# A change to a kernel

A Trainium2 kernel in raw Bass. Each change is traced through the code before it is run; then its result is given, and at the end why.

## The inputs

From the reference program:

~~~python
D_MODEL = 1024
BATCH = 1
SEQ = 256
DEPTH = 1
MIX_WIDTH = D_MODEL
DN_HEADS = 4
DN_HEAD_DIM = MIX_WIDTH // 2 // DN_HEADS
DN_WIDTH = DN_HEADS * DN_HEAD_DIM
CONV_WIDTH = 4
CHUNK = 64
POOL_WINDOWS = (2, 4, 8, 16)
POOL_GROUPS = len(POOL_WINDOWS)
POOL_WIDTH = MIX_WIDTH - DN_WIDTH
POOL_GROUP_DIM = POOL_WIDTH // POOL_GROUPS
IN_WIDTH = 4 * DN_WIDTH + 2 * DN_HEADS + POOL_WIDTH
PEER_HEADS = 8
N_KEYS = 128
N_EXPERTS = N_KEYS * N_KEYS
PEER_QUERY_DIM = 256
PEER_HALF = PEER_QUERY_DIM // 2
PEER_TOPK = 16
PEER_TOKEN_BLOCK = 128
EPS = 1e-6
PLE_DIM = 256
MOBA_HEADS = 8
MOBA_HEAD_DIM = D_MODEL // 16
MOBA_WIDTH = MOBA_HEADS * MOBA_HEAD_DIM
MOBA_BLOCK = 256
MOBA_TOPK = 3
MOBA_Q_CHUNK = 64
RET_HEADS = 4
RET_HEAD_DIM = D_MODEL // 8
RET_WIDTH = RET_HEADS * RET_HEAD_DIM
RET_CHUNK = 256
MIX_WIDTH_2 = MOBA_WIDTH + RET_WIDTH
IN_PROJ_WIDTH = 3 * MOBA_WIDTH + 4 * RET_WIDTH
SEQ_PAD_MULTIPLE = 256
D_FF = 2816
CONV_WIDTH_2 = 3
RMS_EPS = 1e-6
GN_EPS = 1e-5
def setup_inputs(seed=0):
    out = dict(first_inputs(seed))
    for name, value in second_inputs(seed + 1).items():
        if name != "x":
            out[name + "_2"] = value
    return out
def setup_inputs(seed=0):
    import zlib
    import numpy as np
    out = dict(_drawn_inputs(seed))
    spreads = {}
    factors = {'dn_norm_w': 3.133,
     'attn_norm_2': 3.216,
     'ret_norm_2': 7.194,
     'ffn_norm_2': 11.895,
     'conv_b_2': 31.267,
     'ple_norm_2': 200.0,
     'final_norm_2': 23.887,
     'p_2': 8.0,
     'w_ple_2': 8.0,
     'w_ple_gate_2': 8.0}
    for name, (base, spread) in spreads.items():
        noise = np.random.default_rng([zlib.crc32(name.encode()), seed]).standard_normal(out[name].shape)
        drawn = base * np.exp(spread * noise) if base else spread * noise
        out[name] = __import__('jax').numpy.asarray(drawn.astype(out[name].dtype))
    for name, factor in factors.items():
        out[name] = (out[name] * factor).astype(out[name].dtype)
    return out
~~~

## The kernel

This version passes the check below. Parts that the changes do not touch are left out, as marked.

~~~python
import concourse.bass as bass
from concourse import mybir
from contextlib import ExitStack
import numpy as np
F32 = mybir.dt.float32
F32R = mybir.dt.float32r
BF16 = mybir.dt.bfloat16
U32 = mybir.dt.uint32
ALU = mybir.AluOpType
ACT = mybir.ActivationFunctionType
AX = mybir.AxisListType
P = 128
T = 256
TB = T // P
D = 1024
KT = D // P
# ... lines 17 to 19 left out
PG = 4
NH = 8
TOPK = 16
NEG = -3.0e38
# ... lines 24 to 34 stand in the diff
N_PROJ1 = 20
W_OUT1 = W_PROJ1 + N_PROJ1
W_QUERY = W_OUT1 + KT
N_QUERY = 2 * NH
W_EXP = W_QUERY + N_QUERY
N_EXP = P
W_UP = W_EXP + N_EXP
# ... lines 42 to 52 left out
LEAD = 3
assert N_TILES % 4 == 0
CV = {}
_c = 0
for _n, _w in (("norm_mix", KT), ("conv", 48), ("dn_norm", 1), ("pool_scale", PG), ("norm_ffn", KT), ("norm_mid", KT),
               ("attn_norm", KT), ("ret_norm", RH), ("ffn_norm", KT), ("conv2", 3 * FF), ("conv2_b", FF),
               ("ple_norm", KT), ("final_norm", KT)):
# ... lines 60 to 72 stand in the diff
    ctx = ExitStack()
    with ctx:
        s = {n: ctx.enter_context(nc.semaphore("s_" + n)) for n in SEMS}
        top = [-(-nc.sbuf_base // 32) * 32]
        slab = ctx.enter_context(nc.sbuf_tensor("slab", [P, (nc.sbuf_bytes_remaining - 64) // 4], F32))
        def place(name, shape, dt=F32, at=None):
            size = int(np.prod(shape)) * (2 if dt == BF16 else 4)
            size = -(-size // 32) * 32
            if at is None:
                at, top[0] = top[0], top[0] + size
            else:
                at[0], at = at[0] + size, at[0]
            return nc.alloc_sbuf_tensor_at(name, [P] + list(shape), dt, offset=at)
# ... lines 86 to 90 left out
        ident = place("ident", [P])
# ... lines 92 to 94 left out
        small = top[0]
        x = place("x", [KT, T])
        pf = place("pf", [2, T])
        aux_end = top[0]
# ... lines 99 to 110 stand in the diff
        end = top[0]
        assert end <= nc.sbuf_usable_end, end
        a = [arena]
        h32 = place("h32", [KT, T], at=a)
        sq = place("sq", [KT, T], at=a)
# ... lines 116 to 144 left out
        X = place("X", I8, at=a)
# ... lines 146 to 158 left out
        gw_hi = place("gw_hi", [KT, 8], F32R, at=a)
        gw_lo = place("gw_lo", [KT, 8], F32R, at=a)
# ... lines 161 to 165 left out
        for n, w in (("ba", 16), ("beta", 8), ("nbeta", 8), ("t1", 8), ("t2", 8), ("e", 8), ("l", 8), ("ea", 4),
                     ("g", 8), ("gc", 8), ("egc", 4), ("bg", 4), ("kd", 4),
                     ("qk_ms", 16), ("qk_r", 16), ("o_ms", 8), ("o_r", 8)):
            col[n] = tok[:, c:c + w]
            c += w
        a = [common]
# ... lines 172 to 194 stand in the diff
        rgs = place("rgs", [RH, T], at=a)
        vv = place("vv", [TB, D], at=a)
        cs2 = place("cs2", [RH * 3 * P + 3 * P], at=a)
# ... lines 198 to 211 left out
        mix2 = place("mix2", [KT, T], at=a)
        fu = place("fu", [2, T], at=a)
        fg = place("fg", [2, T], at=a)
        gs = place("gs", [KT, T], at=a)
        pt = place("pt", [2, T], at=a)
# ... lines 217 to 227 stand in the diff
            return ap.unsqueeze(2).to_broadcast([P, ap.shape[1], n])
        def m3(ap, n):
            return ap.unsqueeze(1).to_broadcast([P, n, ap.shape[1]])
# ... lines 231 to 234 left out
        def _(sp):
# ... lines 236 to 240 left out
            with sp.Fori(1, N_TILES // 4) as i:
                for p in range(2):
                    sp.wait_ge(s["w_hi"], i * 4 + (2 * p - 2))
                    sp.wait_ge(s["w_lo"], i * 4 + (2 * p - 2))
                    sp.dma_start(raw[:, p, :], wts[bass.ds(i * 2 + p, 1), :, :].rearrange("a p n -> p (a n)"))\
                      .then_inc(rs[p], 16)
            for q in range(4):
                sp.wait_ge(s["norm_h"], 24 + q + 1)
# ... lines 249 to 251 left out
        def _(pl):
            pl.dma_start(ident[:, :], c1[:, 11 * P + PG * T:12 * P + PG * T]).then_inc(s["ident_in"], 16)
            pl.dma_start(gw[:, :, :], gate_w).then_inc(s["gate_w_in"], 16)
# ... lines 255 to 268 stand in the diff
        def split_hi(act, u, j, quad=None):
            if quad is None:
                if u >= N_TILES:
                    return
                act.wait_ge((s["raw0"], s["raw1"])[j // 2], 16 * (u // 4 + 1))
                if u >= RING:
                    act.wait_ge(s["w_used"], u - RING + 1)
            else:
                act.wait_ge((s["raw0"], s["raw1"])[j // 2], quad * 16 + 16)
                act.wait_ge(s["w_used"], quad * 4 + (j - RING + 1))
            nc.scalar.activation(whi[:, j, :], raw_tile(j // 2, j % 2), ACT.Copy).then_inc(s["w_hi"], 1)
        def split_lo(dve, u, j, quad=None):
            if quad is None:
                if u >= N_TILES:
                    return
                dve.wait_ge(s["w_hi"], u + 1)
                if u >= RING:
                    dve.wait_ge(s["w_used"], u - RING + 1)
            else:
                dve.wait_ge(s["w_hi"], quad * 4 + (j + 1))
                dve.wait_ge(s["w_used"], quad * 4 + (j - RING + 1))
            nc.vector.tensor_tensor(wlo[:, j, :], raw_tile(j // 2, j % 2), whi[:, j, :].bitcast(F32),
                                    ALU.subtract).then_inc(s["w_lo"], 1)
# ... lines 292 to 349 left out
                nc.vector.tensor_tensor(sq[:, 0, :], sq[:, 0, :], sq[:, 1, :], ALU.add).then_inc(s["sq_sum"], 1)
# ... lines 351 to 370 left out
        def norm_dve(dve, ch, i, first=1):
# ... lines 372 to 378 left out
                    nc.vector.tensor_copy(pair(x, q), accumulated(q)).then_inc(s["x_got"], 1)
# ... lines 380 to 421 left out
        def _(pe):
            tm = nc.tensor.matmul
# ... lines 424 to 542 left out
            for h in range(DH):
                o = bank(6, P, base=h * T + P)
                tm(o, S1[:, h, :], qd[:, h, :], start=True, stop=False)
                tm(o, Wv[:, DH + h, :], attnT[:, DH + h, :], start=False, stop=True).then_inc(s["o_ps"], 1)
# ... lines 547 to 560 left out
            for n in range(KT):
                pe.wait_ge(s["w_lo"], W_OUT1 + n + 1)
                if n >= 2:
                    pe.wait_ge(s["evac"], W_OUT1 + n - 1)
                gemm_tile(pe, n % RING, bank(n % 2, T), 1 if n == 0 else None)
            def seed(*banks):
                for b0 in banks:
                    m = tm(bank(4 + b0, 512), ident[:, :], x[:, 2 * b0:2 * b0 + 2, :],
                           start=True, stop=False, skip_group_check=True)
                return m
            seed(0, 1)
            square_sum(pe, 1)
# ... lines 573 to 579 stand in the diff
                           start=True, stop=True)
                m.then_inc(s["sc_ps"], 1)
            for j in range(4):
                pe.wait_ge(s["w_lo"], W_QUERY + j + 1)
                pe.wait_ge(s["evac"], W_QUERY + j - 1)
                gemm_tile(pe, j, bank(j % 2, T), 2 if j == 0 else None)
                if j >= 1:
                    pe.wait_ge(s["evac"], W_QUERY + j)
                    if j >= 3:
                        pe.wait_ge(s["scores"], j - 2)
                    scores(j - 1, kk[:, j - 1, :])
            with pe.Fori(1, N_QUERY // 4) as i:
                for j in range(4):
                    pe.wait_ge(s["w_lo"], i * 4 + (W_QUERY + j + 1))
                    pe.wait_ge(s["evac"], i * 4 + (W_QUERY + j - 1))
                    gemm_tile(pe, j, bank(j % 2, T))
                    pe.wait_ge(s["evac"], i * 4 + (W_QUERY + j))
                    pe.wait_ge(s["scores"], i * 4 + (j - 2))
                    scores((j - 1) % 4, kk[:, bass.ds(i * 4 + (j - 1), 1), :].rearrange("p a n -> p (a n)"))
            pe.wait_ge(s["evac"], W_EXP)
            pe.wait_ge(s["scores"], N_QUERY - 2)
            scores(3, kk[:, N_QUERY - 1, :])
            def hidden(j, r):
                gemm_tile(pe, j, bank(r, T))
            for n in range(4):
                pe.wait_ge(s["w_lo"], W_EXP + n + 1)
# ... lines 606 to 680 stand in the diff
                if k % 2 == 0:
                    pe.wait_ge(s["operand"], 4 * 3 + k // 2 + 1)
                j = u % 4
                for tb in range(TB):
                    for half in range(2):
                        m = products(bank(2 * tb + half, 512), ahi[:, k, tb * P:(tb + 1) * P],
                                     alo[:, k, tb * P:(tb + 1) * P], whi[:, j, half * 512:(half + 1) * 512],
                                     wlo[:, j, half * 512:(half + 1) * 512], k == 0, k == KT - 1)
                m.then_inc(s["w_used"], 1)
                if k == 3:
                    pe.wait_ge(s["x_got"], 4)
# ... lines 692 to 694 left out
            for n in range(N_QK2):
                pe.wait_ge(s["w_lo"], W_QK2 + n + 1)
# ... lines 697 to 705 left out
            def att_scores(h):
                r0, jt = MD * (h % 2), h // 2
                rows_ = slice(r0, r0 + MD)
                if h >= 2:
                    pe.wait_ge(s["s_max"], h - 1)
# ... lines 711 to 812 left out
        def _(act):
# ... lines 814 to 898 left out
            for j in range(4):
                hi_for(W_QUERY + j)
                act.wait_ge(s["w_used"], W_QUERY + j + 1)
                A(qs[:, j, :], bank(j % 2, T), ACT.Copy).then_inc(s["evac"], 1)
                if j:
                    act.wait_ge(s["sc_ps"], j)
                    A(sc[:, :, j - 1, :], bank(2 + (j - 1) % 2, T).rearrange("p (b n) -> p b n", b=TB), ACT.Copy)\
                        .then_inc(s["scores"], 1)
            with act.Fori(1, N_QUERY // 4) as i:
                for j in range(4):
                    split_hi(act, None, (j + LEAD) % 4, i + (W_QUERY // 4 + (1 if j + LEAD >= 4 else 0)))
                    act.wait_ge(s["w_used"], i * 4 + (W_QUERY + j + 1))
                    act.wait_ge(s["sc_ps"], i * 4 + (j - 3))
                    A(qs[:, j, :], bank(j % 2, T), ACT.Copy).then_inc(s["evac"], 1)
                    act.wait_ge(s["sc_ps"], i * 4 + j)
                    A(sc[:, :, bass.ds(i * 4 + (j - 1), 1), :].rearrange("p b a n -> p b (a n)"),
# ... lines 915 to 975 stand in the diff
                squares(act, 2, q)
            hi_for(W_V2)
# ... lines 978 to 989 left out
            act.wait_ge(s["w_used"], W_QK2)
            act.wait_ge(s["scale_ok"], 1)
# ... lines 992 to 997 left out
            def att_pt(h):
# ... lines 999 to 1001 left out
                A(pT[:, h % 2, :], bank(4 + h % 2, 3 * P), ACT.Copy).then_inc(s["pt_sb"], 1)
            def att_exp(h):
                act.wait_ge(s["s_max"], h + 1)
# ... lines 1005 to 1067 left out
        def _(dve):
# ... lines 1069 to 1076 left out
            def lo_for(u):
                split_lo(dve, u + LEAD, (u + LEAD) % 4)
# ... lines 1079 to 1081 left out
            V.tensor_tensor(gw_lo[:, :, :], gw[:, :, :], gw_hi[:, :, :].bitcast(F32), ALU.subtract).then_inc(s["gw_lo"], 1)
# ... lines 1083 to 1093 left out
                    V.tensor_copy(ba[0:8, :], bank(3, T, base=T)[0:8, :]).then_inc(s["ba_sb"], 1)
# ... lines 1095 to 1162 left out
            for l in range(1, 7):
# ... lines 1164 to 1181 left out
                if l == 5:
                    V.tensor_tensor(pa[:, :, PAD:], pa[:, :, PAD:], pp[:, :, PAD:], ALU.subtract).then_inc(s["pooled"], 1)
            dve.wait_ge(s["vn_ps"], 1)
            dve.wait_ge(s["w_sb"], 2)
            V.tensor_tensor(of(Wv, 1), of(Wv, 1), i4(4)[:, 0:DH, :], ALU.subtract).then_inc(s["vn_sb"], 1)
# ... lines 1187 to 1189 left out
            V.tensor_scalar(col["o_ms"], bank(2, NI), 1.0 / P, EPS, ALU.mult, ALU.add).then_inc(s["o_ms"], 1)
            dve.wait_ge(s["o_sqrt"], 1)
            V.reciprocal(col["o_r"], col["o_r"]).then_inc(s["o_rn"], 1)
# ... lines 1193 to 1201 left out
            for n in range(KT):
                u = W_OUT1 + n
                lo_for(u)
                dve.wait_ge(s["w_used"], u + 1)
                V.tensor_tensor(x[:, n, :], x[:, n, :], bank(n % 2, T), ALU.add).then_inc(s["evac"], 1)
# ... lines 1207 to 1367 stand in the diff
                for k in (2 * q, 2 * q + 1):
                    m = V.tensor_scalar(h32[:, k, :], bank(4, T, base=k * T), wm[:, k:k + 1], None, ALU.mult)
                m.then_inc(s["norm_h"], 1)
# ... lines 1371 to 1376 left out
            for q in range(4):
                V.tensor_copy(pair(x, q), accumulated(q)).then_inc(s["x_got"], 1)
            for u in range(W_V2 + 1, W_V2 + 4):
                lo_for(u)
            def norm_inverse(i):
                dve.wait_ge(s["ssq"], i + 1)
                V.tensor_scalar(rms[:, :], bank(6, TB), 1.0 / D, EPS, ALU.mult, ALU.add).then_inc(s["norm_ms"], 1)
                dve.wait_ge(s["norm_sqrt"], i + 1)
                V.reciprocal(rms[:, :], rstd[:, :]).then_inc(s["norm_r"], 1)
                dve.wait_ge(s["norm_r"], i + 1)
# ... lines 1387 to 1389 left out
            dve.wait_ge(s["norm_bc"], 3)
            dve.wait_ge(s["x_got"], 4)
            ch(V.tensor_copy(r_row[:, :], bank(7, T)))
            for q in range(4):
# ... lines 1394 to 1396 left out
                m.then_inc(s["norm_h"], 1)
# ... lines 1398 to 1404 left out
            V.tensor_tensor(r_row[:, :], r_row[:, :], bank(7, T), ALU.mult).then_inc(s["scale_ok"], 1)
# ... lines 1406 to 1432 left out
                V.tensor_scalar(mx[:, h, 2:4], mx[:, h, 0:2], -(MD ** -0.5), None, ALU.mult).then_inc(s["s_max"], 1)
# ... lines 1434 to 1463 left out
            V.tensor_tensor(ro[:, :, :], ro[:, :, :], b3(rst[:, 2, :], P), ALU.mult).then_inc(s["r_norm"], 1)
# ... lines 1465 to 1509 left out
            for n in range(KT):
# ... lines 1511 to 1513 left out
                V.tensor_tensor(x[:, n, :], x[:, n, :], gs[:, n, :], ALU.add).then_inc(s["ple_add"], 1)
# ... lines 1515 to 1534 left out
def constants():
    i = np.arange(P)
    low = np.float32(-1e30)
    blk = lambda l: ((i[:, None] >> (l + 1)) == (i[None, :] >> (l + 1))) & (((i[:, None] >> l) & 1) == 1) \
        & (((i[None, :] >> l) & 1) == 0)
    c1 = [i[:, None] <= i[None, :], np.where(i[:, None] > i[None, :], 0, low), blk(0)] + [blk(l).T for l in range(7)]
# ... lines 1541 to 1547 stand in the diff
        log_g = np.log(1.0 - 2.0 ** (-5.0 - r))
        d = np.where(q >= k, np.exp(log_g * np.maximum(q - k, 0)), 0.0) * P ** -0.5
        ret += [d[0:P, :], d[P:, P:]]
    dist = np.where(q <= k, (q - k).astype(np.float64), -1e30)
    c2 = np.concatenate(ret + [dist[0:P, 0:P], dist[P:, :]], axis=1).astype(np.float32)
    return c1, c2
def kernel(**a):
# ... lines 1555 to 1558 left out
    c1, c2 = constants()
# ... lines 1560 to 1598 left out
    got = run(nc, [{"in_" + n: v for n, v in arrays.items()}], core_ids=[0]).results[0]["out_0_dram"]
    return np.ascontiguousarray(got.transpose(1, 0, 2).reshape(D, T).T).reshape(1, T, D)
~~~

## The check

Each version is built for the chip and then run in the instruction-level simulator with its race detector on. The run must end, and the outputs must be finite and agree with the reference within bounds. A version can fail by a data race, a semaphore race, a deadlock, NaN or inf, wrong values, a read of memory that it has not written, or a refusal by the build. The simulator fills memory that was never written with NaN and refuses most reads of bytes that still belong to an earlier tile.

## Change 1, to the kernel above

~~~diff
--- before.py
+++ after.py
@@ -24,11 +24,8 @@
 EPS = 1e-6
 MH, MD = 8, 64
 RH = 4
-EVERY_A, EVERY_B = 8, 4
-CHOSEN_AT = 60
-CV_AT = 48
-GT = 4
-N_GROUPS = T // GT
+BEAT = 1.5
+EXP_AT = (0, 4, 16, 28, 40, 52, 64, 76)
 FF = 2816 // P
 PAD = 16
 W_PROJ1 = 0
@@ -60,13 +57,13 @@
     CV[_n] = _c
     _c += _w
 N_CV = _c
-SEMS = """ba_row ba_sb gw_hi gw_lo scale_ok sq_sum key_eq key_mul x_got r_norm rt_ps ident_in norm_r norm_bc qk_rn
+SEMS = """ba_row ba_sb gw_hi gw_lo scale_ok sq_sum x_got r_norm rt_ps ident_in norm_r norm_bc qk_rn
 qk_bc o_rn o_bc k_used tt_ok attn_ready x_in vec_in c1_in gate_w_in row_in wpool_in keys_in c2_in ple_in
 out_done dve_step ones_ready w_hi w_lo w_used raw0 raw1 x_sq ssq norm_ms norm_sqrt norm_h src_hi operand
 evac conv_done silu_done qk_sq qk_ss qk_ms qk_sqrt qk_norm ba gate_in gate_sig gate_e gate_l gate_ea
 g_ready gb gsub gexp kk qkt kvt kv_ready An_ready AnT AnT_sb amt U U_sb Tp w_ps w_sb kcd_ps kcd_sb s1_ps
 s1_sb vn_ps vn_sb o_ps o_sq o_ss o_ms o_sqrt mix_dn pooled pool_ps mix_pool sc_ps scores seeded cv_ready
-cv_exp cf_ready topk idxT idxT_sb gate_parts oh_eq oh1 g_ps g_mul gelu p_hi p_split s_ps s_max s_exp
+cv_exp zero_ok zeroed count_in pick scat gd0 gd1 g_mul gelu p_hi p_split s_ps s_max s_exp
 s_norm pt_ps pt_sb ao_ps ao_sb v_sb rs_ps rs_sb ro_ps rxc r_sq r_ms r_sqrt mix_ret evac2 rg_done ff_conv
 ff_gelu ff_mul ff_hi ff_split ple_gate ple_hi ple_op ple_add""".split()
 def program(nc, x_t, vecs, wts, c1, gate_w, rows, w_pool, keys, c2, ple_t, out):
@@ -99,12 +96,23 @@
         phi = place("phi", [2, T], F32R)
         plo = place("plo", [2, T], F32R)
         aux = [small]
-        kT = place("kT", [2, T], BF16, at=aux)
-        gT = place("gT", [3, T], BF16, at=aux)
-        iota = place("iota", [P, GT], BF16, at=aux)
-        oh2 = place("oh2", [2, P, GT], BF16, at=aux)
-        oheq = place("oheq", [2, N_EXP // 2, GT], BF16, at=aux)
-        oh1 = place("oh1", [2, 3, N_EXP // 2, GT], BF16, at=aux)
+        v16 = place("v16", [TB, 2, TOPK], at=aux)
+        i16 = place("i16", [TB, 2, TOPK], U32, at=aux)
+        i16f = place("i16f", [TB, 2, TOPK], at=aux)
+        cand = place("cand", [TB, TOPK * TOPK], at=aux)
+        cv = place("cv", [2, TB, TOPK], at=aux)
+        ci = place("ci", [TB, TOPK], U32, at=aux)
+        cj = place("cj", [2, TB, TOPK], U32, at=aux)
+        cf = place("cf", [2, TB, TOPK], at=aux)
+        eq = place("eq", [TB, TOPK, TOPK], at=aux)
+        key = place("key", [2, TB, TOPK], at=aux)
+        gsum = place("gsum", [3, TB], at=aux)
+        gate = place("gate", [TB, NH, TOPK], at=aux)
+        spot = place("spot", [TB, NH, TOPK], U32, at=aux)
+        count = place("count", [TOPK + TB], at=aux)
+        assert aux[0] <= small + 4 * KT * T
+        aux = [small]
+        gd = place("gd", [2, 4, T], at=aux)
         assert aux[0] <= aux_end
         arena = top[0]
         ea = place("ea", [N_EXP, T])
@@ -172,23 +180,9 @@
         qs = place("qs", [4, T], at=a)
         kk = place("kk", [2 * NH, P], at=a)
         assert a[0] <= arena + 4 * T * N_EXP // 2
-        a = [arena + 4 * T * N_EXP // 2]
-        b = list(a)
+        sc_at = N_EXP - 4 * NH // 2
+        a = [arena + 4 * T * sc_at]
         sc = place("sc", [TB, 2 * NH, P], at=a)
-        eq0 = place("eq0", [TB * NH, TOPK, TOPK], at=b)
-        eq1 = place("eq1", [TB * NH, TOPK, TOPK], at=b)
-        cand = place("cand", [TB * NH, TOPK * TOPK], at=a)
-        v16 = place("v16", [TB, 2 * NH, TOPK], at=a)
-        i16 = place("i16", [TB, 2 * NH, TOPK], U32, at=a)
-        i16f = place("i16f", [TB, 2 * NH, TOPK], at=a)
-        cv = place("cv", [TB * NH, TOPK], at=a)
-        ci = place("ci", [TB * NH, TOPK], U32, at=a)
-        cj = place("cj", [2, TB * NH * TOPK], U32, at=a)
-        cf = place("cf", [2, TB * NH * TOPK], at=a)
-        gates = place("gates", [3, TB, P], at=a)
-        gsum = place("gsum", [2, TB * NH], at=a)
-        iota16 = place("iota16", [P], at=a)
-        grest = place("grest", [T], at=a)
         assert a[0] <= end
         a = [common]
         qk2 = place("qk2", [16, T], at=a)
@@ -217,11 +211,11 @@
         pthi = place("pthi", [2, T], F32R, at=a)
         ptlo = place("ptlo", [2, T], F32R, at=a)
         assert a[0] <= end
+        dense = nc.dram_tensor("gates_dense", (N_EXP * P * T, 1), F32).ap()
         ps = ctx.enter_context(nc.psum_tensor("ps", [P, 8, 512], F32))
         flat = ps[:, :, :].rearrange("p b n -> p (b n)")
         def bank(b0, n, base=0):
             return flat[:, b0 * 512 + base:b0 * 512 + base + n]
-        i16s = i16f[:, :, :, :].rearrange("p b (h c) k -> p (b h) c k", c=2)
         def vcol(name, j=0):
             return vec[:, CV[name] + j:CV[name] + j + 1]
         def b3(ap, n):
@@ -255,14 +249,35 @@
             pl.dma_start(row[:, :], rows.partition_broadcast(P)).then_inc(s["row_in"], 16)
             pl.dma_start(cst[:, :], c1[:, 0:11 * P + PG * T]).then_inc(s["c1_in"], 16)
             pl.dma_start(wp[:, :, :], w_pool).then_inc(s["wpool_in"], 16)
+            blank = pf[:, :, :].rearrange("p a t -> p (a t)")
+            nc.gpsimd.memset(blank, 0.0).then_inc(s["zero_ok"], 1)
+            pl.wait_ge(s["zero_ok"], 1)
+            rows_ = dense.rearrange("(p a b) o -> p a (b o)", p=P, b=2 * T)
+            n_rows = rows_.shape[1] // 4
+            for part in range(4):
+                pl.wait_ge(s["evac"], 4 * part + 2)
+                pl.dma_start(rows_[:, part * n_rows:(part + 1) * n_rows, :], m3(blank, n_rows)).then_inc(s["zeroed"], 16)
             pl.wait_ge(s["operand"], 8)
             pl.dma_start(kk[:, :, :], keys).then_inc(s["keys_in"], 16)
-            pl.dma_start(iota16[:, :], c1[:, 12 * P + PG * T:13 * P + PG * T]).then_inc(s["keys_in"], 16)
-            for half_, e in ((0, eq0), (1, eq1)):
-                pl.wait_ge(s["key_eq"], half_ + 1)
-                nc.gpsimd.tensor_tensor(e[:, :, :, :], e[:, :, :, :],
-                                        i16s[:, :, half_, :].unsqueeze(2).to_broadcast([P, TB * NH, TOPK, TOPK]),
-                                        ALU.mult).then_inc(s["key_mul"], 1)
+            pl.wait_ge(s["seeded"], 1)
+            pl.dma_start(count[:, :], c1[:, 12 * P + PG * T:12 * P + PG * T + TOPK + TB]).then_inc(s["count_in"], 16)
+            pl.wait_ge(s["zeroed"], 64)
+            for h in range(NH):
+                pl.wait_ge(s["pick"], h + 1)
+                if h:
+                    pl.wait_ge(s["scat"], 16 * TB * TOPK * h)
+                for tb in range(TB):
+                    for k in range(TOPK):
+                        pl.indirect_dma_start(
+                            out=dense, out_offset=bass.IndirectOffsetOnAxis(ap=spot[:, tb, h, k:k + 1], axis=0),
+                            in_=gate[:, tb, h, k:k + 1], in_offset=None, compute_op=ALU.add).then_inc(s["scat"], 16)
+            pl.wait_ge(s["scat"], 16 * TB * TOPK * NH)
+            by_tile = dense.rearrange("(n p t) o -> p n (t o)", p=P, t=T)
+            for quad in range(N_EXP // 4):
+                if quad >= 2:
+                    pl.wait_ge(s["g_mul"], 4 * (quad - 1))
+                pl.dma_start(gd[:, quad % 2, :, :], by_tile[:, 4 * quad:4 * quad + 4, :])\
+                  .then_inc((s["gd0"], s["gd1"])[quad % 2], 16)
             pl.wait_ge(s["p_split"], N_EXP)
             pl.dma_start(cs2[:, :], c2).then_inc(s["c2_in"], 16)
             pl.dma_start(pt[:, :, :], ple_t).then_inc(s["ple_in"], 16)
@@ -573,7 +588,7 @@
             seed(2)
             norm_row(pe, 1)
             seed(3).then_inc(s["seeded"], 1)
-            pe.wait_ge(s["keys_in"], 32)
+            pe.wait_ge(s["keys_in"], 16)
             def scores(slot, key):
                 for tb in range(TB):
                     m = tm(bank(2 + slot % 2, P, base=tb * P), qs[:, slot, tb * P:(tb + 1) * P], key,
@@ -606,75 +621,21 @@
                 if n >= 2:
                     pe.wait_ge(s["gelu"], n - 1)
                 hidden(n, n % 2)
-            with pe.Fori(1, CHOSEN_AT // 4) as i:
+            with pe.Fori(1, N_EXP // 4) as i:
                 for n in range(4):
                     pe.wait_ge(s["w_lo"], i * 4 + (W_EXP + n + 1))
                     pe.wait_ge(s["gelu"], i * 4 + (n - 1))
                     hidden(n, n % 2)
-            for n in range(4):
-                pe.wait_ge(s["w_lo"], W_EXP + CHOSEN_AT + n + 1)
-                pe.wait_ge(s["gelu"], CHOSEN_AT + n - 1)
-                hidden(n, n % 2)
-                if n == 0:
-                    pe.wait_ge(s["topk"], 1)
-                    pe.wait_ge(s["scores"], N_QUERY)
-                    for q in range(3):
-                        for tb in range(TB):
-                            m = nc.tensor.transpose(bank(2, P, base=q * T + tb * P), gates[:, q, tb, :], ident[:, :])
-                    m.then_inc(s["idxT"], 1)
-            half = N_EXP // 2
-            def gate_group(j):
-                for t in range(GT):
-                    for part in range(3):
-                        m = tm(bank(2 + j, half, base=t * half), oh2[:, j, :, t], oh1[:, j, part, :, t],
-                               start=part == 0, stop=part == 2)
-                m.then_inc(s["g_ps"], 1)
-            for n in range(4):
-                pe.wait_ge(s["w_lo"], W_EXP + half + n + 1)
-                pe.wait_ge(s["gelu"], half + n - 1)
-                hidden(n, n % 2)
-                if n == 1:
-                    pe.wait_ge(s["gate_parts"], 1)
-                for g in ((), (0, 1), (2,), (3, 4))[n]:
-                    pe.wait_ge(s["oh1"], g + 1)
-                    if g >= 2:
-                        pe.wait_ge(s["g_mul"], g - 1)
-                    gate_group(g % 2)
-            with pe.Fori(1, N_EXP // 8) as i:
-                for n in range(4):
-                    pe.wait_ge(s["w_lo"], i * 4 + (W_EXP + half + n + 1))
-                    pe.wait_ge(s["gelu"], i * 4 + (half + n - 1))
-                    hidden(n, n % 2)
-                    pe.wait_ge(s["oh1"], i * 4 + (n + 2))
-                    pe.wait_ge(s["g_mul"], i * 4 + n)
-                    gate_group((n + 1) % 2)
             def add_outer(j, xh, xl):
                 for k in range(KT):
                     m = products(bank(4, T, base=k * T), *w_k(j, k), xh, xl, False, False)
                 m.then_inc(s["w_used"], 1)
-            with pe.Fori(0, N_EXP // 8 - 1) as i:
+            with pe.Fori(0, N_EXP // 4) as i:
                 for n in range(4):
                     pe.wait_ge(s["w_lo"], i * 4 + (W_UP + n + 1))
                     pe.wait_ge(s["p_split"], i * 4 + (n + 1))
                     add_outer(n, phi[:, n % 2, :], plo[:, n % 2, :])
-                    pe.wait_ge(s["oh1"], i * 4 + (N_GROUPS + n + 2))
-                    pe.wait_ge(s["g_mul"], i * 4 + (N_GROUPS + n))
-                    gate_group((n + 1) % 2)
-            for n in range(half - 4, half):
-                pe.wait_ge(s["w_lo"], W_UP + n + 1)
-                pe.wait_ge(s["p_split"], n + 1)
-                add_outer(n % 4, phi[:, n % 2, :], plo[:, n % 2, :])
-                if n < half - 1:
-                    pe.wait_ge(s["oh1"], N_GROUPS + n + 2)
-                    pe.wait_ge(s["g_mul"], N_GROUPS + n)
-                    gate_group((n + 1) % 2)
-            with pe.Fori(0, N_EXP // 8) as i:
-                for n in range(4):
-                    pe.wait_ge(s["w_lo"], i * 4 + (W_UP + half + n + 1))
-                    pe.wait_ge(s["p_split"], i * 4 + (half + n + 1))
-                    add_outer(n, phi[:, n % 2, :], plo[:, n % 2, :])
             pe.wait_ge(s["gelu"], N_EXP)
-            pe.wait_ge(s["g_mul"], 2 * N_GROUPS)
             for k in range(KT):
                 u = W_V2 + k
                 pe.wait_ge(s["w_lo"], u + 1)
@@ -915,61 +876,49 @@
                       bank(2 + (j - 1) % 2, T).rearrange("p (b n) -> p b n", b=TB), ACT.Copy).then_inc(s["scores"], 1)
             act.wait_ge(s["sc_ps"], N_QUERY)
             A(sc[:, :, N_QUERY - 1, :], bank(3, T).rearrange("p (b n) -> p b n", b=TB), ACT.Copy).then_inc(s["scores"], 1)
-            half = N_EXP // 2
             row_of = lambda e: ea[:, e, :] if isinstance(e, int) else \
                 ea[:, bass.ds(e, 1), :].rearrange("p a t -> p (a t)")
-            def gelu(n, quad=None, base=0):
-                u = W_EXP + base + n + LEAD
+            def gelu(n, quad=None):
+                u = W_EXP + n + LEAD
                 if quad is None:
                     split_hi(act, u, u % 4)
-                    act.wait_ge(s["w_used"], W_EXP + base + n + 1)
-                    A(row_of(base + n), bank(n % 2, T), ACT.Gelu).then_inc(s["gelu"], 1)
+                    act.wait_ge(s["w_used"], W_EXP + n + 1)
+                    A(row_of(n), bank(n % 2, T), ACT.Gelu).then_inc(s["gelu"], 1)
                 else:
                     split_hi(act, None, u % 4, quad + u // 4)
-                    act.wait_ge(s["w_used"], quad * 4 + (W_EXP + base + n + 1))
-                    A(row_of(quad * 4 + (base + n)), bank(n % 2, T), ACT.Gelu).then_inc(s["gelu"], 1)
-            with act.Fori(0, CV_AT // 4) as i:
-                for n in range(4):
-                    gelu(n, i)
-            act.wait_ge(s["cv_ready"], 1)
-            A(cv[:, :, :], cv[:, :, :], ACT.Exp).then_inc(s["cv_exp"], 1)
-            with act.Fori(CV_AT // 4, CHOSEN_AT // 4) as i:
-                for n in range(4):
-                    gelu(n, i)
-            gelu(0, None, CHOSEN_AT)
+                    act.wait_ge(s["w_used"], quad * 4 + (W_EXP + n + 1))
+                    A(row_of(quad * 4 + n), bank(n % 2, T), ACT.Gelu).then_inc(s["gelu"], 1)
+            def p_hi(n, quad=None):
+                if quad is None:
+                    act.wait_ge(s["g_mul"], n + 1)
+                    if n >= 2:
+                        act.wait_ge(s["w_used"], W_UP + n - 1)
+                    A(phi[:, n % 2, :], row_of(n), ACT.Copy).then_inc(s["p_hi"], 1)
+                else:
+                    act.wait_ge(s["g_mul"], quad * 4 + (n + 1))
+                    act.wait_ge(s["w_used"], quad * 4 + (W_UP + n - 1))
+                    A(phi[:, n % 2, :], row_of(quad * 4 + n), ACT.Copy).then_inc(s["p_hi"], 1)
             act.wait_ge(s["seeded"], 1)
-            act.wait_ge(s["idxT"], 1)
-            A(kT[:, :, :], bank(2, 2 * T).rearrange("p (q t) -> p q t", q=2), ACT.Copy)
-            A(gT[:, 0, :], bank(3, T), ACT.Copy).then_inc(s["idxT_sb"], 1)
+            for h in range(NH):
+                act.wait_ge(s["cv_ready"], h + 1)
+                A(cv[:, h % 2, :, :], cv[:, h % 2, :, :], ACT.Exp).then_inc(s["cv_exp"], 1)
+                until = EXP_AT[h + 1] if h + 1 < NH else N_EXP - 4
+                if until > EXP_AT[h]:
+                    with act.Fori(EXP_AT[h] // 4, until // 4) as i:
+                        for n in range(4):
+                            gelu(n, i)
+            for n in range(N_EXP - 4, N_EXP):
+                gelu(n)
+                if n == N_EXP - 3:
+                    p_hi(0)
+            split_hi(act, W_UP + LEAD, (W_UP + LEAD) % 4)
             for n in range(1, 4):
-                gelu(n, None, CHOSEN_AT)
-            act.wait_ge(s["gate_parts"], 1)
-            for n in range(4):
-                gelu(n, None, half)
-            with act.Fori(1, N_EXP // 8) as i:
-                for n in range(4):
-                    gelu(n, i, half)
-            def p_hi(n, quad=None, base=0):
-                u = W_UP + base + n + LEAD
-                if quad is None:
-                    if base + n >= 2:
-                        act.wait_ge(s["w_used"], W_UP + base + n - 1)
-                    A(phi[:, n % 2, :], row_of(base + n), ACT.Copy).then_inc(s["p_hi"], 1)
-                    split_hi(act, u, u % 4)
-                else:
-                    act.wait_ge(s["w_used"], quad * 4 + (W_UP + base + n - 1))
-                    A(phi[:, n % 2, :], row_of(quad * 4 + (base + n)), ACT.Copy).then_inc(s["p_hi"], 1)
-                    split_hi(act, None, u % 4, quad + u // 4)
-            act.wait_ge(s["g_mul"], N_GROUPS)
-            for n in range(4):
                 p_hi(n)
-            with act.Fori(1, N_EXP // 8) as i:
+                split_hi(act, W_UP + n + LEAD, (W_UP + n + LEAD) % 4)
+            with act.Fori(1, N_EXP // 4) as i:
                 for n in range(4):
                     p_hi(n, i)
-            act.wait_ge(s["g_mul"], 2 * N_GROUPS)
-            with act.Fori(0, N_EXP // 8) as i:
-                for n in range(4):
-                    p_hi(n, i, half)
+                    split_hi(act, None, (W_UP + n + LEAD) % 4, i + (W_UP + n + LEAD) // 4)
             act.wait_ge(s["p_split"], N_EXP)
             for q in range(4):
                 operand_act(act, 3, h32, q)
@@ -1207,161 +1156,133 @@
                 if n in (4, 6):
                     square_add(dve, ch, 1, n // 2 - 1)
             norm_dve(dve, ch, 1, 3)
-            for u in range(W_QUERY, W_EXP):
-                lo_for(u)
-            half = N_EXP // 2
-            at = [0]
+            at = [W_QUERY]
+            spent = [0.0]
             def next_tile(n=1):
                 for _ in range(n):
-                    if at[0] < half:
-                        lo_for(W_EXP + at[0])
-                        at[0] += 1
-            dve.wait_ge(s["scores"], N_QUERY)
-            sets = [(tb, m) for tb in range(TB) for m in range(2 * NH)]
-            def top16(vals, idx, data, keys_, every):
-                def each(one):
-                    for n, k in enumerate(keys_):
-                        m = one(k)
-                        if n % every == every - 1:
-                            ch(m)
-                            next_tile()
-                    ch(m) if len(keys_) % every else None
-                each(lambda k: V.max(out=vals(k)[:, 0:8], in_=data(k)))
-                each(lambda k: V.max_index(out=idx(k)[:, 0:8], in_max=vals(k)[:, 0:8], in_values=data(k)))
+                    lo_for(at[0])
+                    at[0] += 1
+            def spend(us):
+                spent[0] += us
+                if spent[0] >= BEAT:
+                    spent[0] -= BEAT
+                    next_tile()
+            next_tile(LEAD)
+            def top16(vals, idx, data, sets, us):
+                def each(one, extra):
+                    for k in sets[:-1]:
+                        one(k)
+                        spend(us + extra)
+                    ch(one(sets[-1]))
+                    spend(us + extra)
+                each(lambda k: V.max(out=vals(k)[:, 0:8], in_=data(k)), 0.0)
+                each(lambda k: V.max_index(out=idx(k)[:, 0:8], in_max=vals(k)[:, 0:8], in_values=data(k)), 0.08)
                 each(lambda k: V.match_replace(out=data(k), in_to_replace=vals(k)[:, 0:8], in_values=data(k),
-                                               imm_value=NEG))
-                each(lambda k: V.max(out=vals(k)[:, 8:16], in_=data(k)))
-                each(lambda k: V.max_index(out=idx(k)[:, 8:16], in_max=vals(k)[:, 8:16], in_values=data(k)))
-            top16(lambda k: v16[:, k[0], k[1], :], lambda k: i16[:, k[0], k[1], :], lambda k: sc[:, k[0], k[1], :],
-                  sets, EVERY_A)
-            V.tensor_copy(i16f[:, :, :, :], i16[:, :, :, :])
-            v16s = v16[:, :, :, :].rearrange("p b (h c) k -> p (b h) c k", c=2)
-            for k in range(TB * NH):
-                m = V.tensor_tensor(cand[:, k, :].rearrange("p (a b) -> p a b", b=TOPK),
-                                    b3(v16s[:, k, 0, :], TOPK), m3(v16s[:, k, 1, :], TOPK), ALU.add)
-                if k % EVERY_B == EVERY_B - 1:
-                    next_tile()
-            ch(m)
-            top16(lambda k: cv[:, k, :], lambda k: ci[:, k, :], lambda k: cand[:, k, :], range(TB * NH), EVERY_B)
-            ch(V.tensor_copy(gsum[:, 0, :], cv[:, :, 0]))
-            V.tensor_tensor(cv[:, :, :], cv[:, :, :], b3(gsum[:, 0, :], TOPK), ALU.subtract).then_inc(s["cv_ready"], 1)
-            civ = ci[:, :, :].rearrange("p g k -> p (g k)")
-            V.tensor_scalar(cj[:, 0, :], civ, 4, None, ALU.logical_shift_right)
-            ch(V.tensor_scalar(cj[:, 1, :], civ, 15, None, ALU.bitwise_and))
-            V.tensor_copy(cf[:, :, :], cj[:, :, :]).then_inc(s["cf_ready"], 1)
-            dve.wait_ge(s["keys_in"], 32)
-            dve.wait_ge(s["cf_ready"], 1)
-            eqf = lambda e: e[:, :, :, :].rearrange("p g k j -> p (g k) j")
-            next_tile()
-            nh = TB * NH * TOPK // 2
-            for half_, e in ((0, eq0), (1, eq1)):
+                                               imm_value=NEG), 0.08)
+                each(lambda k: V.max(out=vals(k)[:, 8:16], in_=data(k)), 0.0)
+                each(lambda k: V.max_index(out=idx(k)[:, 8:16], in_max=vals(k)[:, 8:16], in_values=data(k)), 0.08)
+            over_k = lambda ap: ap.unsqueeze(3).to_broadcast([P, TB, TOPK, TOPK])
+            over_j = lambda ap: ap.unsqueeze(2).to_broadcast([P, TB, TOPK, TOPK])
+            eq3 = eq[:, :, :, :].rearrange("p b k j -> p (b k) j")
+            cand4 = cand[:, :, :].rearrange("p b (k j) -> p b k j", k=TOPK)
+            def candidates(h):
+                dve.wait_ge(s["scores"], 2 * h + 2)
+                top16(lambda k: v16[:, k[0], k[1], :], lambda k: i16[:, k[0], k[1], :],
+                      lambda k: sc[:, k[0], 2 * h + k[1], :], [(tb, c) for tb in range(TB) for c in range(2)], 0.28)
+                ch(V.tensor_tensor(cand4, over_k(v16[:, :, 0, :]), over_j(v16[:, :, 1, :]), ALU.add))
+                spend(0.7)
+            def choose(h):
+                best = cv[:, h % 2, :, :]
+                top16(lambda tb: best[:, tb, :], lambda tb: ci[:, tb, :], lambda tb: cand[:, tb, :], [0, 1], 0.42)
+                ch(V.tensor_copy(gsum[:, 0, :], best[:, :, 0]))
+                V.tensor_tensor(best, best, b3(gsum[:, 0, :], TOPK), ALU.subtract).then_inc(s["cv_ready"], 1)
+                print('choose',h,at[0]-W_EXP)
+                spend(0.3)
+            def locate(h):
+                V.tensor_copy(i16f[:, :, :, :], i16[:, :, :, :])
+                V.tensor_scalar(cj[:, 0, :, :], ci[:, :, :], 4, None, ALU.logical_shift_right)
+                ch(V.tensor_scalar(cj[:, 1, :, :], ci[:, :, :], 15, None, ALU.bitwise_and))
+                ch(V.tensor_copy(cf[:, :, :, :], cj[:, :, :, :]))
+                spend(0.5)
+                if h == 0:
+                    dve.wait_ge(s["count_in"], 16)
                 for c in range(2):
-                    m = V.tensor_tensor(eqf(e)[:, c * nh:(c + 1) * nh, :], b3(cf[:, half_, c * nh:(c + 1) * nh], TOPK),
-                                        m3(iota16[:, 0:TOPK], nh), ALU.is_equal)
-                    if c == 0:
-                        next_tile()
-                m.then_inc(s["key_eq"], 1)
-                next_tile()
-            dve.wait_ge(s["cv_exp"], 1)
-            ch(V.tensor_reduce(out=gsum[:, 0, :], in_=cv[:, :, :], op=ALU.add, axis=AX.X))
-            ch(V.reciprocal(gsum[:, 1, :], gsum[:, 0, :]))
-            V.tensor_tensor(gates[:, 2, :, :].rearrange("p b (g k) -> p (b g) k", k=TOPK), cv[:, :, :],
-                            b3(gsum[:, 1, :], TOPK), ALU.mult)
-            for half_, e in ((0, eq0), (1, eq1)):
-                next_tile(2)
-                dve.wait_ge(s["key_mul"], half_ + 1)
-                m = V.tensor_reduce(out=gates[:, half_, :, :].rearrange("p b n -> p (b n)"), in_=eqf(e), op=ALU.add,
-                                    axis=AX.X)
-            m.then_inc(s["topk"], 1)
-            assert at[0] < CHOSEN_AT
-            next_tile(CHOSEN_AT + 1 - at[0])
-            def one_hots(t, j, h):
-                v = [a_[:, q, bass.ds(t, GT)] if not isinstance(t, int) else a_[:, q, t:t + GT]
-                     for a_, q in ((kT, 0), (kT, 1))]
-                V.tensor_tensor(oh2[:, j, :, :], iota[:, :, :], m3(v[1], P), ALU.is_equal)
-                V.tensor_tensor(oheq[:, j, :, :], iota[:, h * half:(h + 1) * half, :], m3(v[0], half),
-                                ALU.is_equal).then_inc(s["oh_eq"], 1)
-            def first_keys_gated(g, t, j):
-                dve.wait_ge(s["oh_eq"], g + 1)
-                v = gT[:, :, t:t + GT] if isinstance(t, int) else gT[:, :, bass.ds(t, GT)]
-                V.tensor_tensor(oh1[:, j, :, :, :], oheq[:, j, :, :].unsqueeze(1).to_broadcast([P, 3, half, GT]),
-                                v.unsqueeze(2).to_broadcast([P, 3, half, GT]), ALU.mult).then_inc(s["oh1"], 1)
-            def apply_gates(g, t, j, h):
-                dve.wait_ge(s["g_ps"], g + 1)
-                v = ea[:, h * half:(h + 1) * half, :].rearrange("p e t -> p t e")
-                v = v[:, t:t + GT, :] if isinstance(t, int) else v[:, bass.ds(t, GT), :]
-                V.tensor_tensor(v, v, bank(2 + j, GT * half).rearrange("p (t e) -> p t e", t=GT), ALU.mult)\
-                 .then_inc(s["g_mul"], 1)
-            def lay_out(n, quad, h):
-                g = n + h * N_GROUPS
-                t = n * GT
-                if quad is not None:
-                    g, t = quad * 4 + g, quad * (4 * GT) + t
-                if quad is not None or g >= 2:
-                    dve.wait_ge(s["g_ps"], g - 1)
-                one_hots(t, n % 2, h)
-                first_keys_gated(g, t, n % 2)
-            def apply(n, quad, h):
-                g = n + h * N_GROUPS
-                t = n * GT
-                if quad is not None:
-                    g, t = quad * 4 + g, quad * (4 * GT) + t
-                apply_gates(g, t, n % 2, h)
-            dve.wait_ge(s["idxT_sb"], 1)
-            ch(V.tensor_tensor(grest[:, :], bank(3, T), gT[:, 0, :], ALU.subtract))
-            ch(V.tensor_copy(gT[:, 1, :], grest[:, :]))
-            ch(V.tensor_tensor(gT[:, 2, :], grest[:, :], gT[:, 1, :], ALU.subtract))
-            V.tensor_copy(iota[:, :, :], b3(iota16[:, :], GT)).then_inc(s["gate_parts"], 1)
-            dve.wait_ge(s["gate_parts"], 1)
-            next_tile()
-            lay_out(0, None, 0)
-            next_tile(half)
-            assert at[0] == half
-            lay_out(1, None, 0)
-            def hidden_step(n, quad=None):
-                u = W_EXP + half + n + LEAD
-                split_lo(dve, None, u % 4, quad + u // 4) if quad is not None else lo_for(u - LEAD)
-                lay_out(n + 2, quad, 0) if n < half - 2 else lay_out(n + 2 - half, None, 1)
-                apply(n, quad, 0)
-            dve.wait_ge(s["gelu"], half)
-            for n in range(4):
-                hidden_step(n)
-            with dve.Fori(1, N_EXP // 8 - 1) as i:
-                for n in range(4):
-                    hidden_step(n, i)
-            for n in range(half - 4, half):
-                hidden_step(n)
-            def p_lo(e, r):
-                dve.wait_ge(s["p_hi"], e + 1)
-                src = ea[:, e, :] if isinstance(e, int) else ea[:, bass.ds(e, 1), :].rearrange("p a t -> p (a t)")
-                V.tensor_tensor(plo[:, r, :], src, phi[:, r, :].bitcast(F32), ALU.subtract).then_inc(s["p_split"], 1)
-            def output_step(n, quad=None, h=0):
-                e = n + 1 + h * half
-                u = W_UP + h * half + n + LEAD
-                if quad is not None or n < half - 1:
-                    p_lo(e if quad is None else quad * 4 + e, (n + 1) % 2)
-                split_lo(dve, None, u % 4, quad + u // 4) if quad is not None else lo_for(u - LEAD)
-                if h == 0:
-                    if quad is not None or n < half - 2:
-                        lay_out(n + 2, quad, 1)
-                    apply(n, quad, 1)
-            p_lo(0, 0)
+                    ch(V.tensor_tensor(eq3, b3(cf[:, c, :, :].rearrange("p b k -> p (b k)"), TOPK),
+                                       m3(count[:, 0:TOPK], TB * TOPK), ALU.is_equal))
+                    spend(0.7)
+                    ch(V.tensor_tensor(eq[:, :, :, :], eq[:, :, :, :], over_j(i16f[:, :, c, :]), ALU.mult))
+                    spend(0.7)
+                    ch(V.tensor_reduce(out=key[:, c, :, :].rearrange("p b k -> p (b k)"), in_=eq3, op=ALU.add, axis=AX.X))
+                    spend(0.7)
+                ch(V.scalar_tensor_tensor(key[:, 0, :, :], key[:, 0, :, :], float(P), key[:, 1, :, :], ALU.mult, ALU.add))
+                V.scalar_tensor_tensor(spot[:, :, h, :], key[:, 0, :, :], float(T), b3(count[:, TOPK:], TOPK),
+                                       ALU.mult, ALU.add)
+                spend(0.3)
+            def weigh(h):
+                print('weigh',h,at[0]-W_EXP)
+                dve.wait_ge(s["cv_exp"], h + 1)
+                soft = cv[:, h % 2, :, :]
+                ch(V.tensor_reduce(out=gsum[:, 1, :], in_=soft, op=ALU.add, axis=AX.X))
+                ch(V.reciprocal(gsum[:, 2, :], gsum[:, 1, :]))
+                V.tensor_tensor(gate[:, :, h, :], soft, b3(gsum[:, 2, :], TOPK), ALU.mult).then_inc(s["pick"], 1)
+                spend(0.5)
+            dve.wait_ge(s["seeded"], 1)
+            for h in range(NH):
+                candidates(h)
+                if h:
+                    weigh(h - 1)
+                choose(h)
+                locate(h)
+            next_tile(3)
+            weigh(NH - 1)
+            next_tile((W_EXP - at[0]) % 4)
+            assert at[0] % 4 == 0 and at[0] + 4 < W_UP, at[0]
+            with dve.Fori(at[0] // 4, W_UP // 4 - 1) as i:
+                for j in range(4):
+                    split_lo(dve, None, (j + LEAD) % 4, i + (j + LEAD) // 4)
+            row_of = lambda e: ea[:, e, :] if isinstance(e, int) else \
+                ea[:, bass.ds(e, 1), :].rearrange("p a t -> p (a t)")
+            def apply(n, oct_=None):
+                got = (s["gd0"], s["gd1"])[n // 4 % 2]
+                if oct_ is None:
+                    dve.wait_ge(got, n // 8 * 16 + 16)
+                    e = n
+                else:
+                    dve.wait_ge(got, oct_ * 16 + (n // 8 * 16 + 16))
+                    e = oct_ * 8 + n
+                V.tensor_tensor(row_of(e), row_of(e), gd[:, n // 4 % 2, n % 4, :], ALU.mult).then_inc(s["g_mul"], 1)
+            def p_lo(n, oct_=None):
+                if oct_ is None:
+                    dve.wait_ge(s["p_hi"], n + 1)
+                    e = n
+                else:
+                    dve.wait_ge(s["p_hi"], oct_ * 8 + (n + 1))
+                    e = oct_ * 8 + n
+                V.tensor_tensor(plo[:, n % 2, :], row_of(e), phi[:, n % 2, :].bitcast(F32), ALU.subtract)\
+                 .then_inc(s["p_split"], 1)
+            lo_for(W_UP - 4)
+            dve.wait_ge(s["gelu"], 2)
+            apply(0)
+            lo_for(W_UP - 3)
+            apply(1)
+            dve.wait_ge(s["g_mul"], 1)
+            p_lo(0)
+            lo_for(W_UP - 2)
+            lo_for(W_UP - 1)
             dve.wait_ge(s["gelu"], N_EXP)
-            for n in range(4):
+            def output_step(n, oct_=None):
+                u = W_UP + n + LEAD
+                if oct_ is not None or n + 2 < N_EXP:
+                    apply(n + 2, oct_)
+                if oct_ is not None or n + 1 < N_EXP:
+                    p_lo(n + 1, oct_)
+                split_lo(dve, None, u % 4, oct_ * 2 + u // 4) if oct_ is not None else lo_for(u - LEAD)
+            with dve.Fori(0, N_EXP // 8 - 1) as i:
+                for n in range(8):
+                    output_step(n, i)
+            for n in range(N_EXP - 8, N_EXP):
                 output_step(n)
-            with dve.Fori(1, N_EXP // 8 - 1) as i:
-                for n in range(4):
-                    output_step(n, i)
-            for n in range(half - 4, half):
-                output_step(n)
-            p_lo(half, 0)
-            with dve.Fori(0, N_EXP // 8 - 1) as i:
-                for n in range(4):
-                    output_step(n, i, 1)
-            for n in range(half - 4, half):
-                output_step(n, None, 1)
             dve.wait_ge(s["w_used"], W_V2)
-            dve.wait_ge(s["g_mul"], 2 * N_GROUPS)
             ch(V.tensor_tensor(wm[:, :], vec[:, CV["norm_mid"]:CV["norm_mid"] + KT],
                                vec[:, CV["attn_norm"]:CV["attn_norm"] + KT], ALU.mult))
             for q in range(4):
@@ -1541,7 +1462,7 @@
     t = np.arange(T)
     inv = [np.broadcast_to(np.float32(1) / np.minimum(t + 1, 2 << g).astype(np.float32), (P, T)) for g in range(PG)]
     c1 = np.concatenate([np.asarray(m, np.float32) for m in c1 + inv + [np.where(i[:, None] <= i[None, :], 0, low),
-                                                                np.eye(P), np.broadcast_to(i, (P, P))]], axis=1)
+                                                                np.eye(P), np.broadcast_to(i[0:TOPK], (P, TOPK)), i[:, None], i[:, None] + P]], axis=1)
     q, k = np.arange(T)[None, :], np.arange(T)[:, None]
     ret = []
     for r in range(RH):
~~~

### Trace

1. The hunks in order.
 - Constants: `CHOSEN_AT`, `CV_AT`, `GT` go; `BEAT = 1.5` and `EXP_AT = (0, 4, 16, 28, 40, 52, 64, 76)` come.
 - `SEMS`: one-hot semaphores go; `zero_ok zeroed count_in pick scat gd0 gd1` come.
 - Placement: the top-k buffers and `gd` overlay `x` from `small`; `sc` moves to `ea` rows 112 on.
 - DRAM: `dense` is new.
 - Pool: memset of `pf`, four zeroing DMAs, `count` load, 256 accumulating scatters, 32 loads into `gd`.
 - PE: gate matmuls go; plain hidden and output loops remain.
 - ACT: per head `cv_ready`, Exp, then a run of gelus.
 - DVE: top-k per head with weight splits inserted by `spend`; then gate multiply and output.
 - Host: `c1` ends in 16 counts and two token columns.

2. Space of the overlay, in bytes: v16, i16, i16f 768; cand 2048 (2816); cv 256 (3072); ci 128 (3200); cj and cf 512 (3712); eq 2048 (5760); key 256 (6016); gsum 32 (6048); gate and spot 2048 (8096); count 96 (8192). The bound is 4*8*256 = 8192, so the assert holds exactly. `gd` is 2*4*256*4 = 8192 and also fits.

3. Does the `count` load overwrite the tail of `x` while DVE still reads it for the norm? Pool has first passed `pl.wait_ge(s["operand"], 8)`, the eighth operand being the last of norm 1, and then `seeded`, which follows the PE reads of `x`. DVE writes to the overlay come after its own norm and its own wait on `seeded`. This closes.

4. `sc` takes 2*16*128*4 = 16384 bytes, rows 112 to 127. Does a gelu write them early? Rows 76 and up are written only after `cv_ready` 8, which comes after `candidates(7)` on DVE, the last reader of `sc`. This closes.

5. Zeroing: 4194304/128/512 gives a = 64 and n_rows = 16, so the source `m3(blank, 16)` has the same shape. Scatters start after `zeroed` 64, the full count of four DMAs. In one scatter, each partition is a different token, so the indices are unique, as the Trainium skill's DMA page requires. Within a head the 16 experts of a token differ. Between heads, `scat` is waited at 512*h, everything issued so far. The largest index is below 2^22, exact in fp32. `gd` loads follow `scat` 4096, so `gate` and `spot` are no longer read. This closes.

6. Tile numbers: W_OUT1 = 20, W_QUERY = 28, W_EXP = 44, W_UP = 172. On DVE `lo_for(u)` calls `split_lo(dve, u + LEAD, ...)`, which waits `w_hi` ≥ u+4 and `w_used` ≥ u. On ACT the query loop splits tile W_QUERY+4i+j+3, so it ends at tile 46 with `w_hi` = 47. `gelu(n)` splits tile 44+n+3, making `w_hi` = 48+n. ACT runs no gelu before `act.wait_ge(s["cv_ready"], 1)`.

7. Can DVE reach each `cv_ready` using only hi splits that ACT has already done? ACT stopped at `cv_ready` h+1 has done gelus 0 to EXP_AT[h]-1, so `w_hi` = 47 + EXP_AT[h]. With r = at[0]-W_EXP, the last call made was `lo_for(44+r-1)`, needing `w_hi` = 47+r. The condition is r ≤ EXP_AT[h] until the subtract that increments `cv_ready`.

8. Sums of `spend`. A candidates `top16` has four sets: 1.12+1.44+1.44+1.12+1.44 = 6.56, plus 0.7, giving 7.26. The choose `top16` has two sets: 0.84+1.0+1.0+0.84+1.0 = 4.68 before `cv_ready`, then 0.3. `locate` is 0.5+6*0.7+0.3 = 5.0. `weigh` is 0.5. Every single spend is below 1.5, so the number of tiles is floor(S/1.5). `next_tile(LEAD)` gives three more, so r = floor(S/1.5)+3-16 = floor(S/1.5)-13.

9. First trip, h = 0. `candidates(0)` ends at S = 7.26. The `top16` of `choose(0)` ends at 11.94, 7 tiles, r = -6 ≤ 0. The score waits are also met: `scores` 2 needs PE tile W_QUERY+2, and `w_lo` is already W_QUERY+6. DVE increments `cv_ready` to 1. S is 12.24 after choose and 17.24 after locate. ACT runs Exp, then `Fori(0, 1)`, gelus 0 to 3, and `w_hi` comes to 51.

10. Second trip, h = 1. `candidates(1)` brings S to 24.50, 16 tiles, r = 3. `weigh(0)` needs `cv_exp` 1, available once ACT had `cv_ready` 1. It brings S to 25.00. `choose(1)` then spends in order:
 - Two max: 25.42, 25.84.
 - Two max_index at 0.50: 26.34, 26.84.
 - First match_replace: 27.34, crossing 27.0.
Eighteen beats are then due. The 17th was at 25.5 (`lo_for(W_EXP+3)`, needing `w_hi` 51, which gelu 3 supplies). The 18th is `lo_for(W_EXP+4)`, splitting tile 51 and waiting `w_hi` ≥ 52.

11. Who raises `w_hi` to 52? Only `gelu(4)`, through its `split_hi` of tile 51. On ACT this lies in `Fori(4//4, 16//4)`, entered after `act.wait_ge(s["cv_ready"], 2)`. The second `cv_ready` increment is DVE's subtract at the end of `choose(1)`, behind the stopped `lo_for`. DVE and ACT therefore wait on each other. Is another hi split ahead of this elsewhere? In the printed loops the lead is 3 in both query and gelu phases. The body of `hi_for` is left out, but the printed query `Fori` fixes the count at 47 after it. The ring also leaves no spare tile: `split_hi` of tile 51 sits inside the gelu body only.

12. Could rounding hide it? The crossing at 27.34 is 0.34 over, and the next crossing at 28.5 is also before 29.68. So r = 6 at `cv_ready` against 4 allowed. At h = 2 the same sum gives S = 47.42, 31 tiles, r = 18 against 16, so the table is short by two throughout. The new `print('choose',h,at[0]-W_EXP)` lines print exactly this r, but no assert tests it.

13. Builder-side checks: after the loop S = 141.42, 94 tiles, r = 81, then 84 after `next_tile(3)`. `weigh(7)` brings S to 141.92 with no new tile, `(W_EXP-at)%4` is 0, and both parts of the assert hold. The tail is ordered: `apply` waits `gd0`/`gd1`, and reuse of `gd` waits `g_mul` 4*(quad-1). Nothing there fails earlier.

14. Weighing: memory overlays and scatters close on printed waits. The cycle of step 11 does not depend on timing, since both counts are fixed in the instruction streams. It is met at the second head, before any scatter result reaches an output. The forecast is a deadlock: DVE waits for `w_hi` 52 while ACT waits for `cv_ready` 2.

Verdict before the run: it deadlocks (chance of passing: 4 in 100).

### Result

The version failed with a data race.

~~~text
RaceCondition: Single-core race (core 0)
READ(x_58) without proper synchronization with prior op WRITE(count_75) that updates s_count_in to 16, but this READ only waited on s_count_in >= 0. The prior op is SDMA packets on SWDGE queue 0 (qPoolDynamic) engines 0,1,2,3,4,5,6,7,8,9,10,11,12,13,14,15 (#10 on engine 0).
Prior Instruction I-204 :  PL DMACopy wait:S[s_seeded]>=1 out=[dt.float32@count_75_set:[[18, 128], [1, 18]]] in=[dt.float32@in_c1_set+2560:[[2578, 128], [1, 18]]] queue=qPoolDynamic mode=Copy oob_is_err=True cce_op=AluOpType.bypass single_packet=False ant_dge_precooked=False  update:S[s_count_in]+=16
Current Instruction I-8112 : DVE TensorScalarPtr out=[dt.float32@h32_78_set+1792:[[2048, 128], [1, 256]]] in=[dt.float32@x_58_set+1792:[[2048, 128], [1, 256]], dt.float32@vec_56_set+68:[[201, 128], [1, 1]], dt.float32@ps_set+1536:[[4096, 128], [1, 256]]] op0=AluOpType.mult reverse0=False op1=AluOpType.mult reverse1=False apply_transpose=False is_tensor_scalar_addr=False is_scalar_tensor_tensor=True is_tensor_tensor_scan=False negate_second_output=False  update:S[s_norm_h]++1
~~~

## Trying a fix

The message pairs Pool's write of `count_75` (I-204, which waited only `s_seeded` >= 1) with DVE's later read of `x_58` at 1792 (I-8112). `vec` offset 68 is 61 + 7, the last tile of `norm_ffn`. The added `count` placement and its load set this off: `count` lies at bytes 8096 to 8192, the tail of `x[:, 7, :]`. `seeded` covers PE's reads, but not this later DVE read. `operand` 8 belongs to the mixer output, likely, since `gemm_tile` takes stage 1 at `W_OUT1` and stage 2 at `W_QUERY`, so step 3 misread it. The load needs DVE's eighth `norm_h`, incremented by I-8112 itself. Separately, the deadlock of step 11 stands: `cv_ready` counts need r up to -6, 6, 18, 30, 42, 54, 65, 77, so every entry of `EXP_AT` after the first must rise by 4.

~~~diff
--- before.py
+++ after.py
@@ -26,5 +26,5 @@
 RH = 4
 BEAT = 1.5
-EXP_AT = (0, 4, 16, 28, 40, 52, 64, 76)
+EXP_AT = (0, 8, 20, 32, 44, 56, 68, 80)
 FF = 2816 // P
 PAD = 16
@@ -261,4 +261,5 @@
             pl.dma_start(kk[:, :, :], keys).then_inc(s["keys_in"], 16)
             pl.wait_ge(s["seeded"], 1)
+            pl.wait_ge(s["norm_h"], 8)
             pl.dma_start(count[:, :], c1[:, 12 * P + PG * T:12 * P + PG * T + TOPK + TB]).then_inc(s["count_in"], 16)
             pl.wait_ge(s["zeroed"], 64)
~~~

`norm_h` 8 puts the load behind DVE's last read of `x`, and `seeded` still covers PE. The new table meets r at each `cv_ready`. In the other direction `weigh(h)` needs r of at least `EXP_AT[h]` - 3, and it has 3, 15, 26, 38, 50, 62, 74, 84, so no new cycle forms. Gelu rows stay below 112 until the scores are read. The scatters and left-out reuse of the memory under `sc` remain the main risks. Chance of passing: 73 in 100.

The patched version passed the check.

The run confirms a passing version; the patched version was not run on a chip. The `norm_h` wait cures the race and keeps the overlay; it gives up a `count` load beside the second norm. The message shows that I-8112 raises `norm_h`; that this is the eighth increment rests on the left-out body of `norm_dve`, and the race detector's silence on the patched version agrees with it. The new `EXP_AT` follows from printed counts, but no run showed the deadlock or tested that hunk alone.

## Why change 1 failed

The rule is that a DMA may overwrite bytes only after every reader of their old contents is ordered before it. It rests on the message, and the Trainium skill's overview calls unsynchronised concurrent access to the same memory a real hazard. A chip has no other order here: a load landing early would corrupt `h32`, depending on timing.

Before the change, `x` was overlaid only with buffers first written by compute after the top-k work, and Pool's `iota16` lay in the arena.

The second fault, not shown by a run, has its own rule. Two engines that feed each other must each be able to reach every increment that the other waits for, using only work already released. Before the change, DVE's top-k held ACT at a single `cv_ready`, after 48 gelus, and once more through PE's `idxT`, after 61.

The trace in hindsight. Step 3 went wrong. It named the right place, then closed it with "the eighth operand being the last of norm 1". The printed `gemm_tile(pe, n % RING, bank(n % 2, T), 1 if n == 0 else None)` at `W_OUT1` and the `2` at `W_QUERY` point to operand set 1, likely increments 5 to 8, feeding the out-projection, which comes before this norm. What the step says of `seeded` holds, but it does not order DVE's later read, so with `operand` 8 too early nothing orders that read before the load. DVE's program order does not hold back a Pool DMA.

The deadlock of steps 10 and 11 is a second fault by the printed counts. It was not run, since the race was reported first, and the patched version mends both at once.

Step 12's "short by two throughout" is false. The heads h = 1 to 5 are short by two, h = 6 and 7 by one (65 against 64, 77 against 76), and h = 0 not at all. Step 14's "memory overlays and scatters close on printed waits" repeats the error of step 3, and so its forecast missed the race, which lies at DVE's multiply of the second norm, before the top-k work and so before the deadlock.

To carry over. When a DMA target is laid over a live buffer, list every engine's last read of the old contents of those bytes and find a wait on a semaphore that each read itself precedes. A PE semaphore does not cover DVE's later read, and a count such as `operand` 8 must be matched to its phase.
